# A change to a kernel

A Trainium2 kernel in raw Bass. Each change is traced through the code before it is run; then its result is given, and at the end why.

## The inputs

From the reference program:

~~~python
D_MODEL = 1024
BATCH = 1
SEQ = 256
DEPTH = 2
N_MIXERS = 2
GRID_W = 64
Q_BLOCK = 128
EPS = 1e-6
A_HEAD_DIM = 64
A_N_HEADS = D_MODEL // (2 * A_HEAD_DIM)
A_ROT = A_HEAD_DIM // 4
ROPE_THETA_1D = 500000.0
B_HEAD_DIM = 128
B_N_HEADS = D_MODEL // B_HEAD_DIM
B_N_KV = max(1, B_N_HEADS // 4)
B_GROUP = B_N_HEADS // B_N_KV
ROPE_THETA_AXIAL = 10000.0
D_FF = -(-8 * D_MODEL // (3 * 256)) * 256
N_A_LAYERS = (DEPTH + 1) // 2
N_B_LAYERS = DEPTH // 2
DEPTH_2 = 1
GMLP_WIDTH = 768
GMLP_GROUPS = 4
GMLP_GROUP_DIM = GMLP_WIDTH // GMLP_GROUPS
GMLP_CHUNK = 128
HEAD_DIM = 64
HEADS_PER_GROUP = 4
DILATED_GROUPS = ((128, 1), (512, 4), (2048, 16))
N_ATTN_GROUPS = 3
N_ATTN_HEADS = N_ATTN_GROUPS * HEADS_PER_GROUP
ATTN_WIDTH = N_ATTN_HEADS * HEAD_DIM
ATTN_OUT_WIDTH = HEADS_PER_GROUP * HEAD_DIM
ATTN_BLOCK = 128
ROPE_THETA = 500000.0
ROT_DIM = HEAD_DIM // 4
N_BRANCHES = 2
IN_WIDTH = 2 * GMLP_WIDTH + 3 * ATTN_WIDTH + N_BRANCHES * D_MODEL
D_FF_2 = 2816
def setup_inputs(seed=0):
    out = dict(first_inputs(seed))
    for name, value in second_inputs(seed + 1).items():
        if name != "x":
            out[name + "_2"] = value
    return out
def setup_inputs(seed=0):
    import zlib
    import numpy as np
    out = dict(_drawn_inputs(seed))
    spreads = {}
    factors = {'ada_b': 2.785,
     'norm1_g': 8.0,
     'norm2_g': 5.829,
     'a_lam_q1': 3.585,
     'a_lam_k1': 8.0,
     'a_lam_q2': 8.0,
     'a_subln_g': 8.0,
     'b_qnorm_g': 8.0,
     'b_knorm_g': 8.0,
     'mix_norm_g_2': 4.736,
     'gmlp_norm_g_2': 8.0,
     'ffn_norm_g_2': 10.926,
     'conv_b_2': 31.464,
     'final_norm_g_2': 8.064}
    for name, (base, spread) in spreads.items():
        noise = np.random.default_rng([zlib.crc32(name.encode()), seed]).standard_normal(out[name].shape)
        drawn = base * np.exp(spread * noise) if base else spread * noise
        out[name] = __import__('jax').numpy.asarray(drawn.astype(out[name].dtype))
    for name, factor in factors.items():
        out[name] = (out[name] * factor).astype(out[name].dtype)
    return out
~~~

## The kernel

This version passes the check below. Parts that the changes do not touch are left out, as marked.

~~~python
import math
from contextlib import ExitStack
import numpy as np
import concourse.bass as bass
from concourse import mybir
F32 = mybir.dt.float32
F32R = mybir.dt.float32r
I32 = mybir.dt.int32
ALU = mybir.AluOpType
ACT = mybir.ActivationFunctionType
AX = mybir.AxisListType
P = 128
D = 1024
S = 256
T = S // P
KD = D // P
# ... lines 17 to 28 left out
QKV_A, WO_A, IN_0, OUT_0, QKV_B, WO_B, IN_1, OUT_1 = 0, 24, 32, 76, 98, 110, 118, 162
# ... lines 30 to 41 left out
    after = dict(zip(range(16, 36), (6, 8, 9, 11, 12, 14, 15, 16, 18, 19, 20, 22, 23, 24, 26, 27, 28, 28, 29, 29)))
# ... lines 43 to 63 left out
SKEW = 4
# ... lines 65 to 85 left out
def program(nc, x_in, c_in, ada_w, ada_b, norm1_g, norm2_g, a_w_qkv, a_w_o, lq1, lk1, lq2, lk2,
# ... lines 87 to 90 left out
    with ctx:
# ... lines 92 to 99 left out
        h_hi = sb("h_hi", [P, KD, S], F32R)
        h_lo = sb("h_lo", [P, KD, S], F32R)
# ... lines 102 to 105 left out
        cond = sb("cond", [P, KD])
        half = sb("half", [P, 20])
        mod = sb("mod", [P, 8 * VECTORS])
        gains = sb("gains", [P, KD])
# ... lines 110 to 152 left out
        hf = at_p("hf", [P, KD, S], 2048)
# ... lines 154 to 171 left out
        c_rows = at_p("c_rows", [KD, P], 11504)
# ... lines 173 to 260 left out
        def _(sp):
# ... lines 262 to 317 left out
            for j in range(8):
                load_tall(WO_A + j, a_w_o[0], j)
# ... lines 320 to 363 left out
            for k in range(KD):
# ... lines 365 to 498 left out
        def _(act):
# ... lines 500 to 513 left out
            def operand(v, column=None):
                for kk in range(4):
                    if v in AFFINE:
                        act.wait_ge(hf_ok, 4 * OLD[v] + kk + 1)
                        nc.scalar.activation(h_hi[:, 2 * kk:2 * kk + 2], hf[:, 2 * kk:2 * kk + 2], ACT.Copy).then_inc(h_hi_ok, 1)
                    else:
                        act.wait_ge(t_done, 4 * TURNED[v] + kk + 1)
                        nc.scalar.activation(h_hi[:, 2 * kk:2 * kk + 2], bank[4 + kk][:].rearrange("p (k s) -> p k s", k=2),
# ... lines 522 to 542 left out
            def part_operand(o, t, p, gain=None, shift=None):
# ... lines 544 to 546 left out
                if gain is None:
                    nc.scalar.activation(h_hi[:, k0:k1, tok], bank[4 + 2 * p + t][:].rearrange("p (k s) -> p k s", s=P),
                                         ACT.Copy).then_inc(half_hi, 1)
                    return
                for k in range(k0, k1):
                    part = bank[4 + p][:, k % 2 * S + t * P:k % 2 * S + (t + 1) * P]
                    if shift is None:
                        last = nc.scalar.activation(h_hi[:, k, tok], part, ACT.Copy, scale=gain[:, k:k + 1])
# ... lines 555 to 558 left out
            def boundary(r, o, nxt, gain, shift=None):
                first = nxt - SKEW + SPL
# ... lines 561 to 587 left out
                nc.scalar.activation(gate_row[:, h * CH:(h + 1) * CH], bank[7][:], ACT.Copy).then_inc(gate_ok, 1)
            def gate(n):
                gate_half(n, 0)
                gate_half(n, 1)
            act.wait_ge(const_ok, 3)
            nc.scalar.activation(stat[:, MISC + 7:MISC + 8], ones[:, 0:1], ACT.Silu)
            act.wait_ge(setup_t, 1)
            nc.scalar.activation(cond[:], bank[5][:, 0:KD], ACT.Silu).then_inc(setup, 1)
            for n, (src, first, rows, group) in enumerate((
                    (norm1_g[0], 0, 8, 0), (norm1_g[1], 8, 8, 0), (norm2_g[0], 16, 8, 0), (norm2_g[1], 24, 8, 0),
                    (mix_g[0], 32, 8, 0), (ffn_g_c[0], 40, 8, 0), (subln_g[0], 48, 1, 0))):
                act.dma_start(stage_v[first:first + rows, group, :], src.rearrange("(k p) -> k p", p=P)).then_inc(vec_in, 16)
            act.dma_start(stage_v[49:53, 0, :], b_spatial[0]).then_inc(vec_in, 16)
            act.dma_start(stage_v[0:96, 2, :], ada_b.rearrange("l (k p) -> (l k) p", p=P)).then_inc(vec_in, 16)
            act.dma_start(stage_v[0:3 * KF, 1, :], conv_w[0].rearrange("j (k p) -> (j k) p", p=P)).then_inc(vec_in, 16)
            act.dma_start(stage_v[3 * KF:4 * KF, 1, :], conv_b[0].rearrange("(k p) -> k p", p=P)).then_inc(vec_in, 16)
            square_0(0)
            scale_0(0)
            for kk in range(4):
                act.wait_ge(t_done, kk + 1)
                nc.scalar.activation(hf[:, 2 * kk:2 * kk + 2], bank[4 + kk][:].rearrange("p (k s) -> p k s", k=2),
                                     ACT.Copy).then_inc(raw_x, 1)
            def high_0(kk):
                act.wait_ge(hf_ok, kk + 1)
                nc.scalar.activation(h_hi[:, 2 * kk:2 * kk + 2], hf[:, 2 * kk:2 * kk + 2], ACT.Copy).then_inc(h_hi_ok, 1)
            act.wait_ge(setup_t, 2)
            nc.scalar.activation(vecs[:], bank[1][:, 0:237], ACT.Copy).then_inc(setup, 1)
            split(0)
            split(1)
            high_0(0)
            high_0(1)
            for m in range(2, SPL):
                split(m)
            high_0(2)
            high_0(3)
            def exp_a(i):
                act.wait_ge(nmx_ok, i + 1)
                for c in range(2):
                    for t in range(T):
                        n = 4 * i + 2 * c + t
                        last = nc.scalar.activation(
                            prob_a[:, i % 2, c, t], bank[SCORE_BANKS_A[i] + c][:, t * S:(t + 1) * S], ACT.Exp,
                            bias=stat[:, NMX + n:NMX + n + 1], scale=0.125, accum_out=stat[:, DEN + n:DEN + n + 1])
                last.then_inc(exp_ok, 1)
            def take_chunk_a(c):
                act.wait_ge(mm_done, [m for m, n in CHUNK_DONE_A.items() if n == c][0] + 1)
                for t in range(T):
                    last = nc.scalar.activation(proj[:, t, c * CH:(c + 1) * CH], bank[2 * BANKS_A[c] + t][:], ACT.Copy)
                last.then_inc(evac, 1)
            for m in range(24):
                if m + LEAD in QK_STEPS_A:
                    n = QK_STEPS_A[m + LEAD]
                    act.wait_ge(qk_t, n + 1)
                    nc.scalar.activation(qkT[:, 2 * n:2 * n + 2], bank[4 + n % 4][:].rearrange("p (k s) -> p k s", k=2),
                                         ACT.Copy).then_inc(qk_a, 1)
                if m + LEAD_EV in CHUNK_DONE_A and m < 20:
                    take_chunk_a(CHUNK_DONE_A[m + LEAD_EV])
                if m == 22:
                    take_chunk_a(5)
                if m in (19, 20):
                    exp_a(m - 19)
                if m < 23:
                    split(QKV_A + SPL + m)
                if m == 8:
                    act.wait_ge(setup_t, 3)
                    nc.scalar.activation(w_spT[:], bank[7][:].rearrange("p (g t) -> p g t", g=4), ACT.Copy).then_inc(setup, 1)
                if m == 9:
                    act.wait_ge(setup_v, 1)
                    nc.scalar.activation(stat[:, MISC + 4:MISC + 6], stat[:, MISC + 2:MISC + 4], ACT.Exp).then_inc(setup, 1)
            def high_a(p):
                act.wait_ge(t_done, 4 * TURNED[1] + p + 1)
                nc.scalar.activation(h_hi[:, 2 * p:2 * p + 2], bank[PAIR_BANKS_A[p]][:].rearrange("p (k s) -> p k s", k=2),
                                     ACT.Copy, scale=stat[:, MISC + 6:MISC + 7]).then_inc(h_hi_ok, 1)
            NH = 8
            for i in range(NH + 3):
                if 2 <= i < NH:
                    exp_a(i)
                if 2 <= i < NH + 2:
                    h = i - 2
# ... lines 667 to 674 stand in the diff
                    h = i - 3
                    act.wait_ge(pv_ok, h + 1)
                    for t in range(T):
                        last = nc.scalar.activation(att[:, t, h * P:(h + 1) * P], bank[PV_BANKS_A[h]][:, t * P:(t + 1) * P],
# ... lines 679 to 685 stand in the diff
                    high_a(2 + m - WO_A)
                if m >= WO_A + 2:
                    gate_half(0, m - WO_A - 2)
            boundary(0, 0, IN_0, gains, mod[:, 24:32])
            def silu(base, f, c, b, turn=None):
                act.wait_ge(mm_done, at(base + 4 * (c + 1), turn, LOOP))
                for t in range(T):
                    last = nc.scalar.activation(act_s[:, b, t], bank[2 * b + t][:, 0:HC], ACT.Silu)
                last.then_inc(s_act, 1)
            def u_high(f, c, b, turn=None):
                act.wait_ge(u_t, at(NCH_FF * f + c + 1, turn, 2))
                nc.scalar.activation(u_hi[:, cols(2 * c, turn, 4, 2), :], bank[4 + b][:].rearrange("p (k s) -> p k s", k=2),
                                     ACT.Copy).then_inc(u_hi_ok, 1)
            def feed_forward(base, f, gate_n):
                for j in range(4):
                    split(base + SPL + j)
                silu(base, f, 0, 0)
                for turn in range(5):
                    for j in range(LOOP):
                        if j % 4 == 3:
                            u_high(f, j // 4, j // 4, turn)
                        split(base + 4 + SPL + j, turn)
                        if j % 4 == 3:
                            silu(base, f, 1 + j // 4, 1 - j // 4, turn)
                        if f == 0 and 8 * turn + j in (18, 22):
                            gate_half(gate_n, (8 * turn + j - 18) // 4)
                for k in range(KF - SKEW):
                    if k == 3:
                        u_high(f, NCH_FF - 1, 0)
                    split(base + 4 * NCH_FF + SPL + k)
                    if f == 1 and k in (15, 17):
                        gate_half(gate_n, (k - 15) // 2)
            feed_forward(IN_0, 0, 1)
            boundary(1, 1, QKV_B, gains, mod[:, 48:56])
            def take_chunk_b(n):
                act.wait_ge(mm_done, QKV_B + 4 * n + 4)
                c = CHUNKS_B[n]
                for t in range(T):
                    last = nc.scalar.activation(proj[:, t, c * CH:(c + 1) * CH], bank[n % 2 * 2 + t][:], ACT.Copy)
                last.then_inc(evac, 1)
            def squares_b(h0, h1, tokens, part):
                act.wait_ge(evac, 7 + part)
                for t in tokens:
                    for h in range(h0, h1):
                        last = nc.scalar.activation(square_a[:, t, h], proj[:, t, h * P:(h + 1) * P], ACT.Square,
                                                    accum_out=stat[:, SS + 2 * h + t:SS + 2 * h + t + 1])
                last.then_inc(qk_sq1, 1)
            def take_queries(p):
                act.wait_ge(qk_t, 8 + 1 + p + 1)
                nc.scalar.activation(qkT[:, 2 * p:2 * p + 2], bank[4 + (2 * p + 1 if p == 0 else 2 * p) % 3][:].rearrange(
                    "p (k s) -> p k s", k=2), ACT.Copy).then_inc(qk_a, 1)
            def exp_b(i):
                act.wait_ge(nmx_ok, 8 + i + 1)
                if i >= 2:
                    act.wait_ge(wgt_t, 8 + i - 1)
                for t in range(T):
                    n = 2 * i + t
                    last = nc.scalar.activation(prob_b[:, i % 2, t], bank[4 + i % 3][:, t * S:(t + 1) * S], ACT.Exp,
                                                bias=stat[:, NMX + n:NMX + n + 1], scale=stat[:, RDEN + n:RDEN + n + 1],
                                                accum_out=stat[:, DEN + n:DEN + n + 1])
                last.then_inc(exp_ok, 1)
            def take_probs(i):
                act.wait_ge(wgt_t, 8 + i + 1)
                if i >= 2:
                    act.wait_ge(pv_ok, 8 + i // 2)
                nc.scalar.activation(probT_b[:, i % 2], bank[4 + i % 3][:].rearrange("p (k s) -> p k s", k=2),
                                     ACT.Copy).then_inc(wgt_ev, 1)
            def high_b(p):
                act.wait_ge(pv_ok, 8 + p + 1)
                nc.scalar.activation(h_hi[:, 2 * p:2 * p + 2], bank[7][:].rearrange("p (k s) -> p k s", k=2),
                                     ACT.Copy).then_inc(h_hi_ok, 1)
            for m in range(8):
                if m == 3:
                    take_chunk_b(0)
                    squares_b(8, 10, (1,), 0)
                split(QKV_B + SPL + m)
                if m == 5:
                    gate_half(2, 0)
                    nc.scalar.activation(stat[:, MISC + 1:MISC + 2], half[:, 0:1], ACT.Exp)
# ... lines 765 to 803 left out
            boundary(3, 3, IN_C, vecs[:, MIX_V:MIX_V + KD])
# ... lines 805 to 838 left out
            def y_high(j):
                act.wait_ge(y_t, j + 1)
                to = y_hi[:, 2 * j:2 * j + 2] if j < 3 else h_hi[:, 6:8]
# ... lines 842 to 887 left out
            for m in range(OUT_C, UP_C - SKEW):
                split(m + SPL)
            boundary(4, 5, UP_C, vecs[:, FFN_V:FFN_V + KD])
# ... lines 891 to 922 left out
        def _(v_):
# ... lines 924 to 972 left out
            def make_gains(first, g):
                v_.wait_ge(ada_col, COLUMN[g] + 1)
                ve.scalar_tensor_tensor(out=gains[:], in0=mod[:, 8 * g:8 * g + 8], scalar=1.0,
                                        in1=vecs[:, first:first + KD], op0=ALU.add, op1=ALU.mult).then_inc(gain_ok, 1)
            def operand(v, gain=None, shift=None, column=None, then=None):
# ... lines 978 to 983 left out
                for kk in range(4):
# ... lines 985 to 991 left out
                    out_, hi = h_lo[:, 2 * kk:2 * kk + 2], h_hi[:, 2 * kk:2 * kk + 2].bitcast(F32)
# ... lines 993 to 1027 left out
            def part_operand(o, t, p, gain=None, shift=None):
# ... lines 1029 to 1031 left out
                hi, lo = h_hi[:, k0:k1, tok], h_lo[:, k0:k1, tok]
# ... lines 1033 to 1044 left out
                for k in range(k0, k1):
                    last = ve.scalar_tensor_tensor(out=h_lo[:, k, tok], in0=bank[4 + p][:, k % 2 * S + t * P:k % 2 * S + (t + 1) * P], scalar=gain[:, k:k + 1],
                                                   in1=h_hi[:, k, tok].bitcast(F32), op0=ALU.mult, op1=ALU.subtract)
                last.then_inc(half_lo, 1)
            def boundary(r, s, o, nxt, gain, shift=None, gated=None, before=None):
                first = nxt - SKEW + SPL
# ... lines 1051 to 1074 left out
            def modulate(h):
# ... lines 1076 to 1089 left out
                for kk in (2 * h, 2 * h + 1):
                    v_.wait_ge(h_hi_ok, kk + 1)
                    ve.tensor_tensor(h_lo[:, 2 * kk:2 * kk + 2], hf[:, 2 * kk:2 * kk + 2],
                                     h_hi[:, 2 * kk:2 * kk + 2].bitcast(F32), ALU.subtract).then_inc(h_lo_ok, 1)
# ... lines 1094 to 1138 left out
                    link(ve.tensor_scalar(n, n, ROUND, None, ALU.subtract))
                    link(ve.scalar_tensor_tensor(out=r, in0=n, scalar=-hi, in1=ang[:], op0=ALU.mult, op1=ALU.add))
                    link(ve.scalar_tensor_tensor(out=r, in0=n, scalar=-mid, in1=r, op0=ALU.mult, op1=ALU.add))
                    link(ve.scalar_tensor_tensor(out=r, in0=n, scalar=-lo, in1=r, op0=ALU.mult, op1=ALU.add))
                    link(ve.tensor_scalar(r, r, quarter, None, ALU.add))
                    link(ve.tensor_scalar(r, r, PI_IN, -PI_IN, ALU.min, ALU.max))
                ve.tensor_copy(stat[:, MISC + 7:MISC + 8], stat[:, MISC + 2:MISC + 3]).then_inc(setup_v, 1)
                v_.wait_ge(setup, 5)
                for h in range(2):
                    ve.tensor_copy(rope_c_sb[:, :, 0, 8 * h:8 * h + 8], ang_r[:, :, 0])
                ve.tensor_scalar(rope_c_sb[:, :, 1, 0:8], ang_r[:, :, 1], -1.0, None, ALU.mult)
                link(ve.tensor_copy(rope_c_sb[:, :, 1, 8:16], ang_r[:, :, 1]))
            PI_IN = float(np.nextafter(np.float32(math.pi), np.float32(0)))
            def rotate(first, heads, table, tmp, need):
                v_.wait_ge(evac, need)
                q = proj[:, :, first:first + heads * 64].rearrange("p t (h d) -> p t h d", d=64)[:, :, :, 0:16]
                for h in range(2):
                    for t in range(T):
                        last = ve.tensor_tensor(
                            tmp[:, t, :, 8 * h:8 * h + 8], q[:, t, :, 8 - 8 * h:16 - 8 * h],
                            table[:, t, 1, 8 * h:8 * h + 8].unsqueeze(1).to_broadcast([P, heads, 8]), ALU.mult)
                link(last)
                for t in range(T):
                    last = ve.tensor_tensor(q[:, t], q[:, t], table[:, t, 0].unsqueeze(1).to_broadcast([P, heads, 16]), ALU.mult)
                link(last)
                for t in range(T):
                    last = ve.tensor_tensor(q[:, t], q[:, t], tmp[:, t], ALU.add)
                last.then_inc(rope_ok, 1)
            def max_a(i):
                v_.wait_ge(sc_ok, i + 1)
                for c in range(2):
                    n = MX + 4 * i + 2 * c
                    last = ve.tensor_reduce(stat[:, n:n + 2], bank[SCORE_BANKS_A[i] + c][:].rearrange("p (t s) -> p t s", t=2),
                                            AX.X, ALU.max)
                link(last)
                ve.tensor_scalar(stat[:, NMX + 4 * i:NMX + 4 * i + 4], stat[:, MX + 4 * i:MX + 4 * i + 4], -0.125, None,
                                 ALU.mult).then_inc(nmx_ok, 1)
            for m in range(21):
                if m == 8:
                    rotate(0, 16, rope_a_sb, rope_t[:, :, 0:16], 2)
                if m == 13:
                    rotate(1024, 16, rope_a_sb, rope_t[:, :, 16:32], 4)
                if m == 18:
                    max_a(0)
                if m == 19:
                    max_a(1)
                low(QKV_A + SPL + m)
                if m == 7:
                    minus_lambda()
                if m == 10:
                    minus_lambda_end()
            NH = 8
            def low_a(p):
                v_.wait_ge(h_hi_ok, 4 * OLD[1] + p + 1)
                ve.scalar_tensor_tensor(out=h_lo[:, 2 * p:2 * p + 2], in0=bank[PAIR_BANKS_A[p]][:].rearrange("p (k s) -> p k s", k=2),
                                        scalar=stat[:, MISC + 6:MISC + 7], in1=h_hi[:, 2 * p:2 * p + 2].bitcast(F32),
                                        op0=ALU.mult, op1=ALU.subtract).then_inc(h_lo_ok, 1)
            def scale_a(h):
                v_.wait_ge(qk_r, h + 1)
                for t in range(T):
                    last = ve.tensor_scalar(att[:, t, h * P:(h + 1) * P], bank[PV_BANKS_A[h]][:, t * P:(t + 1) * P],
                                            stat[:, RSTD + 2 * h + t:RSTD + 2 * h + t + 1], None, ALU.mult)
                last.then_inc(o_ok, 1)
            for i in range(1, NH + 1):
                if 5 <= i <= 8:
                    scale_a(i - 5)
                if 2 <= i < NH:
                    max_a(i)
                if 1 <= i <= NH:
                    h = i - 1
                    v_.wait_ge(exp_ok, h + 1)
                    r = stat[:, RDEN + 4 * h:RDEN + 4 * h + 4]
                    link(ve.reciprocal(r, stat[:, DEN + 4 * h:DEN + 4 * h + 4]))
                    link(ve.scalar_tensor_tensor(out=r[:, 2:4], in0=r[:, 2:4], scalar=neg_lam, in1=stat[:, DEN + 4 * h:DEN + 4 * h + 2],
                                                 op0=ALU.mult, op1=ALU.mult))
                    if h >= 2:
                        v_.wait_ge(wgt_t, h - 1)
                    for t in range(T):
                        last = ve.scalar_tensor_tensor(out=wgt[:, h % 2, t], in0=prob_a[:, h % 2, 1, t], scalar=r[:, 2 + t:3 + t],
# ... lines 1218 to 1228 stand in the diff
            for m in range(WO_A, IN_0 - SKEW):
                if m == WO_A + 2:
                    take_vector(3)
                if m < WO_A + 2:
                    low_a(2 + m - WO_A)
                low(m + SPL)
            def gains_2():
                take_vector(4)
                make_gains(N2_V, 4)
            boundary(0, 0, 0, IN_0, gains, mod[:, 24:32], gated=0, before=gains_2)
            def glu(f, c, b, turn=None):
                v_.wait_ge(s_act, at(NCH_FF * f + c + 1, turn, 2))
                for t in range(T):
                    last = ve.tensor_tensor(act_u[:, b, t], bank[2 * b + t][:, HC:CH], act_s[:, b, t], ALU.mult)
                last.then_inc(u_ok, 1)
            def u_low(f, c, b, turn=None):
                v_.wait_ge(u_hi_ok, at(NCH_FF * f + c + 1, turn, 2))
                ve.tensor_tensor(u_lo[:, cols(2 * c, turn, 4, 2), :], bank[4 + b][:].rearrange("p (k s) -> p k s", k=2),
                                 u_hi[:, cols(2 * c, turn, 4, 2), :].bitcast(F32), ALU.subtract).then_inc(u_lo_ok, 1)
            def feed_forward(base, f):
                for j in range(4):
                    low(base + SPL + j)
                glu(f, 0, 0)
                for turn in range(5):
                    for j in range(LOOP):
                        if j % 4 == 3:
                            u_low(f, j // 4, j // 4, turn)
                        low(base + 4 + SPL + j, turn)
                        if j % 4 == 3:
                            glu(f, 1 + j // 4, 1 - j // 4, turn)
                for k in range(KF - SKEW):
                    if k == 3:
                        u_low(f, NCH_FF - 1, 0)
                    low(base + 4 * NCH_FF + SPL + k)
            feed_forward(IN_0, 0)
            def gains_3():
                make_gains(N1_V + KD, 7)
            boundary(1, 1, 1, QKV_B, gains, mod[:, 48:56], gated=1, before=gains_3)
            def squares_b(h0, h1):
                q = proj[:, 0, h0 * P:h1 * P].rearrange("p (h d) -> p h d", d=P)
                link(ve.tensor_tensor(square_d[:, 0:h1 - h0], q, q, ALU.mult))
                ve.tensor_reduce(stat[:, SS:SS + 20].rearrange("p (h t) -> p t h", t=2)[:, 0, h0:h1], square_d[:, 0:h1 - h0],
                                 AX.X, ALU.add).then_inc(qk_sq0, 1)
            def rotate_b(h0, h1, a):
                q = proj[:, :, h0 * P:h1 * P].rearrange("p t (h q e r) -> p t h q e r", q=2, e=2, r=32)
                sw = swap_b[:, :, h0:h1].rearrange("p t h (q e r) -> p t h q e r", q=2, e=2)
                tab = table_b[:, :, a, 1].rearrange("p t (q e r) -> p t q e r", q=2, e=2)
                for e in range(2):
                    for qq in range(2):
                        last = ve.tensor_tensor(sw[:, :, :, qq, e], q[:, :, :, qq, 1 - e],
                                                tab[:, :, qq, e].unsqueeze(2).to_broadcast([P, T, h1 - h0, 32]), ALU.mult)
                q = proj[:, :, h0 * P:h1 * P].rearrange("p t (h d) -> p t h d", d=P)
                if a == 1:
                    v_.wait_ge(qk_sq1, 1)
                to = q if a == 1 else turned[:, :, h0:h1]
                link(last)
                link(ve.tensor_tensor(to, q, table_b[:, :, a, 0].unsqueeze(2).to_broadcast([P, T, h1 - h0, P]), ALU.mult))
                return ve.tensor_tensor(to, to, swap_b[:, :, h0:h1], ALU.add)
            def turn(p, part):
                v_.wait_ge(evac, 7 + part)
                rotate_b(2 * p, 2 * p + 2, 0).then_inc(rope_ok, 1)
            def scale_keys():
                v_.wait_ge(qk_r, 9)
                k = proj[:, :, 1024:1280].rearrange("p t (h d) -> p t h d", d=P)
                r = stat[:, RSTD + 16:RSTD + 20].rearrange("p (h t) -> p t h", t=2)
                for t in range(T):
                    last = ve.tensor_tensor(k[:, t], k[:, t], r[:, t].unsqueeze(2).to_broadcast([P, 2, P]), ALU.mult)
                last.then_inc(rope_ok, 1)
            def query_scales(part):
                v_.wait_ge(qk_r, 9 + part)
                first = 8 * (part - 1)
                link(ve.tensor_scalar(stat[:, RDEN + first:RDEN + first + 8], stat[:, RSTD + first:RSTD + first + 8], P ** -0.5,
                                      None, ALU.mult))
            def max_b(i):
                v_.wait_ge(sc_ok, 8 + i + 1)
                n = MX + 2 * i
                link(ve.tensor_reduce(stat[:, n:n + 2], bank[4 + i % 3][:].rearrange("p (t s) -> p t s", t=2), AX.X, ALU.max))
                ve.scalar_tensor_tensor(out=stat[:, NMX + 2 * i:NMX + 2 * i + 2], in0=stat[:, n:n + 2], scalar=-1.0,
# ... lines 1307 to 1315 left out
            def low_b(p):
                v_.wait_ge(h_hi_ok, 4 * OLD[4] + p + 1)
                ve.tensor_tensor(h_lo[:, 2 * p:2 * p + 2], bank[7][:].rearrange("p (k s) -> p k s", k=2),
                                 h_hi[:, 2 * p:2 * p + 2].bitcast(F32), ALU.subtract).then_inc(h_lo_ok, 1)
# ... lines 1320 to 1370 left out
            def gains_5():
                take_vector(10)
                make_gains(N2_V + KD, 10)
# ... lines 1374 to 1376 left out
            boundary(3, 3, 3, IN_C, vecs[:, MIX_V:MIX_V + KD], gated=3)
# ... lines 1378 to 1400 left out
            def y_low(j):
                v_.wait_ge(y_hi_ok, j + 1)
                to, hi = (y_lo[:, 2 * j:2 * j + 2], y_hi[:, 2 * j:2 * j + 2]) if j < 3 else (h_lo[:, 6:8], h_hi[:, 6:8])
# ... lines 1404 to 1485 left out
            for m in range(OUT_C, UP_C - SKEW):
                low(m + SPL)
            boundary(4, 5, 5, UP_C, vecs[:, FFN_V:FFN_V + KD])
# ... lines 1489 to 1545 left out
        def _(pe):
            mm = nc.tensor.matmul
            def wide(m, u, b, v, turn=None, wait_operand=False, wait_1=None):
# ... lines 1549 to 1553 left out
                for t in range(T):
# ... lines 1555 to 1557 left out
                    for k in range(2):
                        hi, lo = (h[:, 2 * u + k, t * P:(t + 1) * P] for h in (h_hi, h_lo))
# ... lines 1560 to 1587 left out
            def first_wide(m0, o, src):
                for t in range(T):
                    for u in range(4):
# ... lines 1591 to 1596 left out
                        for k in range(2):
                            hi, lo = (h[:, 2 * u + k, t * P:(t + 1) * P] for h in (h_hi, h_lo))
# ... lines 1599 to 1619 left out
            def last_tall(m0, a_hi, a_lo, k0, count=SKEW, base=0, only=False, between=None, mid=None, wait_low=None):
                for t in range(T):
                    for n in range(2):
                        last = part_tall(m0, a_hi, a_lo, k0, count, t, n, base, only, wait_low=wait_low,
                                         mid=mid if (t, n) == (T - 1, 1) else None)
                        if (t, n) != (T - 1, 1):
                            last.then_inc(part_mm, 1)
                        if (t, n) == (0, 1) and between is not None:
                            between()
# ... lines 1629 to 1655 left out
            def reduce_vector(g):
                pe.wait_ge(ada_done, 8 * (g + 1))
                if g:
                    pe.wait_ge(ada_col, COLUMN[g])
                for q in range(8):
                    last = mm(sums_of(g)[:, q:q + 1], acc_of(g)[:, q * P:(q + 1) * P], ones[:, 0:1], start=True, stop=True)
                last.then_inc(ada_red, 1)
            def reduce_after(m):
                if m in REDUCE_AFTER:
                    reduce_vector(REDUCE_AFTER[m])
            def gate(n, h):
                g = GATES[n]
                if h == 0:
                    pe.wait_ge(ada_done, 8 * (g + 1))
                if 2 * n + h:
                    pe.wait_ge(gate_ok, 2 * n + h)
                mm(bank[7][:], ones[:], acc_of(g)[:, h * CH:(h + 1) * CH], start=True, stop=True).then_inc(gate_mm, 1)
            pe.wait_ge(const_ok, 4)
            pe.wait_ge(c_load, 16)
            nc.tensor.transpose(bank[5][:, 0:KD], c_rows[:], ident[0:KD, 0:KD]).then_inc(setup_t, 1)
# ... lines 1676 to 1680 left out
            reduce_vector(0)
# ... lines 1682 to 1684 left out
            for m in range(8):
# ... lines 1686 to 1688 left out
                if m == 4:
                    reduce_vector(1)
# ... lines 1691 to 1699 left out
                    for t in range(T):
                        last = nc.tensor.transpose(bank[4 + n % 4][:, k * S + t * P:k * S + (t + 1) * P],
                                                   proj[:, t, (2 * f + k) * P:(2 * f + k + 1) * P], ident[:])
                last.then_inc(qk_t, 1)
            def scores_a(i):
                if i == 0:
                    pe.wait_ge(qk_a, 5)
                    pe.wait_ge(evac, 5)
                if i == 1:
                    pe.wait_ge(qk_a, 6)
                if i == 2:
                    pe.wait_ge(qk_a, 8)
                if i == 3:
                    pe.wait_ge(evac, 6)
                if i >= 2:
                    pe.wait_ge(exp_ok, i - 1)
                for t in range(T):
                    for c in range(2):
                        last = mm(bank[SCORE_BANKS_A[i] + c][:, t * S:(t + 1) * S], qkT[64 * c:64 * c + 64, i, t * P:(t + 1) * P],
                                  qkT[64 * c:64 * c + 64, 8 + i, :], start=True, stop=True)
                last.then_inc(sc_ok, 1)
            for m in range(8, 24):
                if m in QK_STEPS_A:
                    n = QK_STEPS_A[m]
                    if n == 0:
                        pe.wait_ge(evac, 3)
                    pe.wait_ge(rope_ok, n // 4 + 1)
                    qk_transposes(n, n)
                if m in BANKS_FREE_A:
                    pe.wait_ge(evac, BANKS_FREE_A[m])
                if m in (21, 22):
                    scores_a(m - 21)
                tile_a(m)
            scores_a(2)
            NH = 8
            def pair_a(p):
                pe.wait_ge(o_ok, (4, 4, 6, 8)[p])
                if p == 2:
                    pe.wait_ge(wgt_ev, 8)
                if p in (1, 3):
                    pe.wait_ge(h_lo_ok, 4 * OLD[1] + (p + 1) // 2)
                for t in range(T):
                    for k in range(2):
                        last = nc.tensor.transpose(bank[PAIR_BANKS_A[p]][:, k * S + t * P:k * S + (t + 1) * P],
                                                   att[:, t, (2 * p + k) * P:(2 * p + k + 1) * P], ident[:])
                last.then_inc(t_done, 1)
            def turn_a(h):
                pe.wait_ge(wgt_ok, h + 1)
                if h == 0:
                    pe.wait_ge(exp_ok, 2)
                if h:
                    pe.wait_ge(wgt_ev, h)
                for t in range(T):
                    for k in range(2):
                        last = nc.tensor.transpose(bank[4][:, k * S + t * P:k * S + (t + 1) * P],
                                                   wgt[:, h % 2, t, k * P:(k + 1) * P], ident[:])
                last.then_inc(wgt_t, 1)
            def times_v_a(h):
                pe.wait_ge(wgt_ev, h + 1)
                if h >= 3:
                    pe.wait_ge(o_ok, h - 2 if h < 6 else h - 1)
                for t in range(T):
                    for k in range(2):
                        last = mm(bank[PV_BANKS_A[h]][:, t * P:(t + 1) * P], wgtT[:, h % 2, k, t * P:(t + 1) * P],
                                  proj[:, k, 2048 + h * P:2048 + (h + 1) * P], start=(k == 0), stop=(k == 1))
                last.then_inc(pv_ok, 1)
            def out_a(k):
                if k == 0:
                    pe.wait_ge(exp_ok, NH)
                pe.wait_ge(h_lo_ok, 4 * OLD[1] + k // 2 + 1)
                tall(WO_A + k, h_hi, h_lo, k, k == 0, False)
            for i in range(2, NH + 1):
                if 3 <= i < NH:
                    scores_a(i)
                turn_a(i - 2)
                if i == NH:
                    pair_a(0)
                if i >= 3:
# ... lines 1778 to 1795 stand in the diff
                pe.wait_ge(u_ok, at(NCH_FF * f + c + 1, turn, 2))
                for k in range(2):
                    for t in range(T):
                        last = nc.tensor.transpose(bank[4 + b][:, k * S + t * P:k * S + (t + 1) * P],
                                                   act_u[:, b, t, k * P:(k + 1) * P], ident[:])
                last.then_inc(u_t, 1)
            def feed_forward(base, f, v, gate_n, then):
                first_wide(base, v, xn)
                for turn in range(5):
                    for j in range(LOOP):
                        if j % 4 == 3:
                            u_transpose(f, j // 4, j // 4, turn)
                        wide(base + 4 + j, j % 4, 1 - j // 4, v, turn)
                        reduce_after(base + 4 + 8 * turn + j)
                        if f == 0 and 8 * turn + j in (16, 20):
                            gate(gate_n, (8 * turn + j - 16) // 4)
                down = base + 4 * NCH_FF
                pe.wait_ge(u_lo_ok, NCH_FF * f + 1)
                for n in (1, 0):
                    if n == 0:
                        pe.wait_ge(u_ok, NCH_FF * (f + 1))
                    for k in range(2):
                        half_tall(down + k, u_hi, u_lo, k, n, first=k == 0)
                reduce_after(down)
                reduce_after(down + 1)
                for k in range(2, KF - SKEW):
                    if k == 3:
                        u_transpose(f, NCH_FF - 1, 0)
                    if k % 2 == 0:
                        pe.wait_ge(u_lo_ok, NCH_FF * f + k // 2 + 1)
                    tall(down + k, u_hi, u_lo, k, False, False, order=(1, 0))
                    reduce_after(down + k)
                    if f == 1 and k in (14, 17):
                        gate(gate_n, (k - 14) // 3)
                pe.wait_ge(u_lo_ok, NCH_FF * (f + 1))
                last_tall(down + KF - SKEW, u_hi, u_lo, KF - SKEW, mid=then)
            feed_forward(IN_0, 0, 0, 1, lambda: half_transposes(1, 0, xn))
            def pair_transposes_b(src, b):
                for k in range(2):
                    for t in range(T):
                        last = nc.tensor.transpose(bank[b][:, k * S + t * P:k * S + (t + 1) * P],
                                                   src[:, t, k * P:(k + 1) * P], ident[:])
                last.then_inc(qk_t, 1)
            def keys_b():
                pe.wait_ge(rope_ok, 3)
                pair_transposes_b(proj[:, :, 1024:1280], 4)
            def queries_b(p):
                pe.wait_ge(rope_ok, 3 + p + 1)
                if p >= 2:
                    pe.wait_ge(wgt_ev, 8 + 2 * p - 2)
                pair_transposes_b(turned[:, :, 2 * p:2 * p + 2].rearrange("p t h d -> p t (h d)"), 4 + (2 * p + 1 if p == 0 else 2 * p) % 3)
            def scores_b(i):
                pe.wait_ge(qk_d, (1, 1, 2, 3)[i // 2])
                pe.wait_ge(qk_a, 9 if i < 2 else 10)
                if i >= 3:
                    pe.wait_ge(wgt_ev, 8 + i - 2)
                for t in range(T):
                    last = mm(bank[4 + i % 3][:, t * S:(t + 1) * S], qkT[:, i, t * P:(t + 1) * P], qkT[:, 8 + i // 4, :],
                              start=True, stop=True)
                last.then_inc(sc_ok, 1)
            def prob_transposes_b(h):
                pe.wait_ge(wgt_ok, 8 + h + 1)
                for t in range(T):
                    for k in range(2):
                        last = nc.tensor.transpose(bank[4 + h % 3][:, k * S + t * P:k * S + (t + 1) * P],
                                                   prob_b[:, h % 2, t, k * P:(k + 1) * P], ident[:])
                last.then_inc(wgt_t, 1)
            def times_v_b(p):
                if p == 0:
                    pe.wait_ge(gate_ok, 6)
                else:
                    pe.wait_ge(h_lo_ok, 4 * OLD[4] + p)
                for h in (2 * p, 2 * p + 1):
                    pe.wait_ge(wgt_ev, 8 + h + 1)
                    v0 = 1280 + h // 4 * P
                    for k in range(2):
                        last = mm(bank[7][:, h % 2 * S:h % 2 * S + S], proj[:, k, v0:v0 + P], probT_b[:, h % 2, k],
                                  start=(k == 0), stop=(k == 1))
                last.then_inc(pv_ok, 1)
            def tall_b(k):
# ... lines 1876 to 1878 left out
                tall(WO_B + k, h_hi, h_lo, k, k == 0, False)
            first_wide(QKV_B, 1, xn)
            for m in range(4, 8):
                wide(QKV_B + m, m % 4, 1, 3)
                reduce_after(QKV_B + m)
                if m == 4:
                    gate(2, 0)
# ... lines 1886 to 1889 left out
            gate(2, 1)
# ... lines 1891 to 1920 left out
            for t in range(T):
                for n in range(2):
                    last = part_tall(WO_B + KD - SKEW, h_hi, h_lo, KD - SKEW, SKEW, t, n, 0,
# ... lines 1924 to 1927 left out
                    if (t, n) == (0, 1):
                        reduce_vector(10)
# ... lines 1930 to 1992 left out
            for m in range(24, 47):
# ... lines 1994 to 2016 left out
                elif m < 46:
# ... lines 2018 to 2021 left out
                    for t in range(T):
# ... lines 2023 to 2025 left out
                        for k in range(4):
                            hi, lo = (h[:, 4 * j + k, t * P:(t + 1) * P] for h in (h_hi, h_lo))
# ... lines 2028 to 2043 left out
            for n in range(2):
                for t in range(T):
                    last = part_tall(BR_B, h_hi, h_lo, 6, 2, t, n, 4, True)
# ... lines 2047 to 2051 left out
            for t in range(T):
                for n in range(2):
                    pe.wait_ge(half_lo, pieces_done(4, t, 0))
                    part_tall(OUT_C, h_hi, h_lo, 0, SKEW, t, n, only=True, last_k=False)
# ... lines 2056 to 2060 left out
            last_tall(OUT_C + SKEW, h_hi, h_lo, SKEW, mid=lambda: half_transposes(5, 0, xn))
# ... lines 2062 to 2076 left out
            for k in range(KF - SKEW):
# ... lines 2078 to 2084 left out
            last_tall(DOWN_C + KF - SKEW, u_hi, u_lo, KF - SKEW)
# ... lines 2086 to 2119 left out
~~~

## The check

Each version is built for the chip and then run in the instruction-level simulator with its race detector on. The run must end, and the outputs must be finite and agree with the reference within bounds. A version can fail by a data race, a semaphore race, a deadlock, NaN or inf, wrong values, a read of memory that it has not written, or a refusal by the build. The simulator fills memory that was never written with NaN and refuses most reads of bytes that still belong to an earlier tile. The race detector takes semaphore waits and drains, with what follows from them, as order. Queue order serves between TensorE's matmuls and transposes, except in the row-tile case below; on another engine it does not order a compute instruction's write after an earlier compute instruction's read, whatever the distance. It also counts as data races, when nothing orders them, two engines on one PSUM bank and 32-partition quadrant, reads included; two matmuls from different row tiles of one tiling mode into one bank and quadrant; and two Pool instructions in which different Q7 cores both read or both write the same 16 partitions, the cores being counted from each operand's start partition. A wait on an engine's compute instruction covers its earlier compute instructions. Most reads of SBUF or PSUM bytes last written under another tensor's name are refused, padding included.

## Change 1, to the kernel above

~~~diff
--- before.py
+++ after.py
@@ -667,8 +667,8 @@
                     act.wait_ge(wgt_t, h + 1)
                     nc.scalar.activation(wgtT[:, h % 2], bank[4][:].rearrange("p (k s) -> p k s", k=2),
                                          ACT.Copy).then_inc(wgt_ev, 1)
-                if i == 8:
-                    high_a(0)
+                if i in (8, 9):
+                    high_a(i - 8)
                 if i == 10:
                     split(QKV_A + SPL + 23)
                 if i >= 3:
@@ -679,7 +679,6 @@
                                                     ACT.Square, scale=stat[:, RDEN + 4 * h + t:RDEN + 4 * h + t + 1],
                                                     accum_out=stat[:, SS + 2 * h + t:SS + 2 * h + t + 1])
                     last.then_inc(o_sq, 1)
-            high_a(1)
             for m in range(WO_A, IN_0 - SKEW):
                 split(m + SPL)
                 if m < WO_A + 2:
@@ -1218,11 +1217,11 @@
                                                        in1=prob_a[:, h % 2, 0, t], op0=ALU.mult, op1=ALU.add)
                     last.then_inc(wgt_ok, 1)
             low_a(0)
+            scale_a(4)
             low(QKV_A + SPL + 21)
-            scale_a(4)
+            low_a(1)
+            scale_a(5)
             low(QKV_A + SPL + 22)
-            scale_a(5)
-            low_a(1)
             scale_a(6)
             low(QKV_A + SPL + 23)
             scale_a(7)
@@ -1778,18 +1777,17 @@
                     times_v_a(i - 3)
             turn_a(7)
             out_a(0)
+            pair_a(1)
+            out_a(1)
             times_v_a(6)
             times_v_a(7)
-            pair_a(1)
-            for k in range(1, KD - SKEW):
-                out_a(k)
-                if k == 3:
-                    reduce_vector(3)
-                if k in (1, 2):
-                    pair_a(k + 1)
-                if k >= 2:
-                    gate(0, k - 2)
-            last_tall(WO_A + KD - SKEW, h_hi, h_lo, KD - SKEW, between=lambda: reduce_vector(4),
+            pair_a(2)
+            out_a(2)
+            out_a(3)
+            pair_a(3)
+            reduce_vector(3)
+            gate(0, 0)
+            last_tall(WO_A + KD - SKEW, h_hi, h_lo, KD - SKEW, between=lambda: (gate(0, 1), reduce_vector(4)),
                       mid=lambda: half_transposes(0, 0, xn),
                       wait_low=lambda j: pe.wait_ge(h_lo_ok, 4 * OLD[1] + 2 + j // 2 + 1))
             def u_transpose(f, c, b, turn=None):
~~~

### Trace

1. The diff, hunk by hunk.
   - ACT: `high_a(1)` moves from after the `range(NH + 3)` loop to i = 9, between the `wgtT` copy of h = 7 and the Square of h = 6. It touches `t_done`, `h_hi_ok`, `h_hi[:, 2:4]` and `bank[PAIR_BANKS_A[1]]`.
   - ACT: the old `high_a(1)` line goes.
   - VectorE: the order becomes low_a(0), scale_a(4), low(SPL+21), low_a(1), scale_a(5), low(SPL+22), scale_a(6), low(SPL+23), scale_a(7). It touches `h_lo`, `att`, `o_ok`, `h_lo_ok`.
   - TensorE: pair_a(1) and out_a(1) move ahead of times_v_a(6) and (7). Then come pair_a(2), out_a(2), out_a(3), pair_a(3), reduce_vector(3), gate(0,0). gate(0,1) enters `between` of `last_tall`, before reduce_vector(4). Nothing is resized.

2. Which banks do the moved transposes use? `PAIR_BANKS_A` and `PV_BANKS_A` are left out, but the waits show a consistent map.
   - times_v_a(3), (4), (5) wait for `o_ok` 1, 2, 3, so three banks rotate: call them a, b, c.
   - times_v_a(6) and (7) wait for 5 and 6, which are scale_a(4) and scale_a(5). They reuse b and c, so bank a is spared after scale_a(3).
   - pair_a(0) waits for `o_ok` 4, which frees a. pair_a(1) waits for `h_lo_ok` +1 and pair_a(3) for +2, so these reuse a.
   - pair_a(2) waits for `wgt_ev` 8, which frees bank 4.
   - On this map, an earlier pair_a(1) shares no bank with times_v_a(6) or (7).

3. pair_a(1), data and banks. It reads `att` heads 2 and 3. scale_a(2) and scale_a(3) write them, and `o_ok` 4 covers both. It overwrites pair 0, whose readers are high_a(0) and low_a(0). `low_a` begins with `v_.wait_ge(h_hi_ok, 4 * OLD[1] + p + 1)`, so `h_lo_ok` +1 stands for both readers. The waits are inside the function and moved with it.

4. Can high_a(1) overwrite `h_hi[:, 2:4]` while a QKV matmul still reads it? It waits for pair 1's `t_done`, and that transpose follows all QKV tiles on TensorE. The Trainium skill's TensorE page says matmuls start and complete in program order, and a transpose is a matmul. The increment therefore covers those reads. `h_lo[:, 2:4]` is written only after the matching `h_hi_ok`.

5. First possible cycle: ACT at i = 9 now blocks on pair 1.
   - Before it, ACT has done the `wgtT` copies of h = 6 and 7, high_a(0) at i = 8 and Squares up to h = 5.
   - TensorE reaches pair_a(1) after turn_a(7) (`wgt_ok` 8, `wgt_ev` 7) and out_a(0) (`exp_ok` 8, `h_lo_ok` +1). low_a(0) needs only high_a(0).
   - So pair_a(1) needs nothing that ACT does after i = 9's `wgtT` copy. high_a(1) is released.

6. VectorE against that. scale_a(4) waits for `qk_r` 5, which rests on the Square of h = 4 at ACT i = 7; times_v_a(4) came in TensorE's loop at i = 7. low_a(1) waits for high_a(1), released in step 5. scale_a(5) rests on h = 5 at ACT i = 8, after times_v_a(5) in TensorE's trip i = 8. The producer of `qk_r` is left out.

7. out_a(1) ahead of times_v_a(6): are weight tile 25's halves ready?
   - `for m in range(2, SPL)` suggests SPL of at least 3; the four-tile `last_tall`, whose tiles ACT splits before the boundary, points to at least 4. The line is left out.
   - ACT splits up to SPL+22 before this phase, so 25 is included.
   - With SPL = 4, low 25 is low(SPL+21), after scale_a(4) and before low_a(1). With SPL = 3 it comes after scale_a(5), still released by step 6.
   - For activations it waits for `h_lo_ok` +1. Operand k = 1 lies in pair 0. That is right.

8. times_v_a(6): `wgt_ev` 7, `o_ok` 5. times_v_a(7): `wgt_ev` 8, `o_ok` 6. All these come from steps 5 and 6. ACT then runs Square h = 6 on `pv_ok` 7, split(SPL+23), Square h = 7. VectorE runs scale_a(6) and (7), so `o_ok` reaches 8.

9. pair_a(2): `o_ok` 6 and `wgt_ev` 8, heads 4 and 5 complete. out_a(2) and out_a(3) wait for `h_lo_ok` +2, which is low_a(1). ACT's split(24+SPL) before high_a(2) and split(25+SPL) before high_a(3) can need only tiles already issued, namely out_a(0) to out_a(3). pair_a(3) waits for `o_ok` 8 and +2, so bank a is free and heads 6 and 7 are scaled.

10. gate(0,0) writes bank 7 with no `gate_ok` wait, since 2n+h is 0. Its cover against readers of the PV products is pair_a(3)'s `o_ok` 8; the old order had the same cover and it still precedes. Bank 7 cannot be pair 3's bank: the old code issued gate(0,0) directly after pair_a(3) too.

11. reduce_vector(3) now precedes gate(0,0). Its earlier neighbours still precede it: out_a(3), and pair_a(3) with `o_ok` 8. It keeps `ada_done` 32 and `ada_col`. Could `ada_done` 32 need gate 0? The old order ran reduce_vector(3) before gate(0,1), so completion of vector 2's gate was not needed. A dependence on only its first half is nowhere in the printed lines.

12. gate(0,1) inside `between`: it follows pieces (0,0) and (0,1).
   - Those pieces need `h_lo_ok` +3 and +4, which come from low_a(2) and low_a(3), ahead of VectorE's take_vector(3).
   - gate(0,1) waits for `gate_ok` 1, which ACT gives at m = 26, before boundary. gate_half(0,1) follows at m = 27, also before boundary.
   - `half_transposes(0, 0, xn)` comes in piece (1,1), later than gate(0,1). A gated residual can therefore obtain both gate halves first.
   - The tuple evaluates left to right, so gate(0,1) still precedes reduce_vector(4).

13. A remaining suspicion: the accumulator slot of vector 2 is released later, now after tiles 28 to 31 have been used in two pieces. If loading those tiles waited behind chunks of vector 4, and those behind this slot, a cycle would arise. The `acc_of` ring, the Pool code and the SP waits are left out, so this stays unproved.

14. Forecast: no printed line breaks. The riskiest new access is pair_a(1)'s write over pair 0's bank before the last PV products, closed by `pe.wait_ge(h_lo_ok, 4 * OLD[1] + (p + 1) // 2)` together with `o_ok` 4. The residual risk is a hang through the unseen slot waits of step 13. The version is expected to pass.

Verdict before the run: it passes the check (chance of passing: 73 in 100).

### Result

The version passed the check.

## Why change 1 passed

A near version deadlocked:

~~~text
DeadlockException: Deadlock detected!
simulate(): machine quiescent with 33 timeline(s) still parked — deadlock:
  core 0 I-1116: parked on SemWait { wait: SyncWait { sync_type: semaphore, id: 181, ant_name: Some("o_sq"), wait_mode: sem_ge_imm, wait_value: Some(8), wait_reg: None }, receive_overhead_ns: 35 }
  core 0 I-1486: parked on SemWait { wait: SyncWait { sync_type: semaphore, id: 180, ant_name: Some("pv_ok"), wait_mode: sem_ge_imm, wait_value: Some(8), wait_reg: None }, receive_overhead_ns: 8 }
[cut]
~~~

From that version to this one:

~~~diff
--- before.py
+++ after.py
@@ -668,6 +668,6 @@
                     nc.scalar.activation(wgtT[:, h % 2], bank[4][:].rearrange("p (k s) -> p k s", k=2),
                                          ACT.Copy).then_inc(wgt_ev, 1)
-                if i == 8:
-                    high_a(0)
+                if i in (8, 9):
+                    high_a(i - 8)
                 if i == 10:
                     split(QKV_A + SPL + 23)
@@ -680,5 +680,4 @@
                                                     accum_out=stat[:, SS + 2 * h + t:SS + 2 * h + t + 1])
                     last.then_inc(o_sq, 1)
-            high_a(1)
             for m in range(WO_A, IN_0 - SKEW):
                 split(m + SPL)
~~~

The easiest place to break was the cross-engine chain around head 7. VectorE now runs `low_a(1)` before `scale_a(5)`, and `low_a` opens with `v_.wait_ge(h_hi_ok, 4 * OLD[1] + p + 1)`. `times_v_a(7)` waits for `o_ok` 6, which only `scale_a(5)` supplies. So `high_a(1)` must run on ACT before ACT waits for head 7's product.

`if i in (8, 9): high_a(i - 8)` ensures this. There `high_a(1)` waits only for pair 1's `t_done`; the `wgtT` copy before it waits for `wgt_t` 8 from `turn_a(7)`, which stands before `pair_a(1)`. TensorE's `pair_a(1)` stands before `times_v_a(6)`, after `turn_a(7)` and `out_a(0)`, whose printed ACT inputs all come earlier. ACT blocks on `pv_ok` 8 only at i = 10.

The near version kept `high_a(1)` after the loop, behind the Square of h = 7. That closes a ring: `pv_ok` 8, `times_v_a(7)`, `o_ok` 6, `scale_a(5)`, `low_a(1)`, `high_a(1)`, `pv_ok` 8. The message shows I-1486 parked on `pv_ok` 8, a value that in the printed lines only ACT's wait before that Square asks for, and I-1116 on `o_sq` 8, which the same Square would raise. `times_v_a(6)` escapes because its `o_ok` 5 comes from `scale_a(4)`, ahead of `low_a(1)`.

The deciding rule is in the code: each engine's stream stops at an unmet wait, and a ring of such waits cannot end.

On a chip. No chip run of this version is shown, and a pass in the simulator leaves that open.

The trace in hindsight. The forecast was right. Steps 5, 6 and 8 decided it: they follow `high_a(1)` at i = 9 through `low_a(1)` and `scale_a(5)` to `o_ok` 6 and `times_v_a(7)`, which is the ring the near version closed. Step 14 named the bank write by `pair_a(1)` as the riskiest new access and looked for a hang only in the unseen slot waits; the near run shows that a different placement of `high_a(1)` is enough to hang. Step 2 rested on inferred bank maps, step 7 on an inferred SPL, and steps 11 and 13 on the left-out `GATES` and accumulator ring. The pass settles, for the simulator, that no hang arises from step 13's slot waits and that no bank conflict was reported.

To carry over. When one engine's wait is moved ahead of work that another engine needs, follow the semaphores round every engine and check that the awaited producer stands before its own engine's wait on that work.
